# A change to a kernel

A Trainium2 kernel in raw Bass. Each change is traced through the code before it is run; then its result is given, and at the end why.

## The inputs

From the reference program:

~~~python
D_MODEL = 1024
BATCH = 1
SEQ = 256
DEPTH = 2
N_MEM = 256
D_FF = 2816
EPS = 1e-6
GLA_HEADS = 4
GLA_DK = D_MODEL // 2 // GLA_HEADS
GLA_DV = D_MODEL // GLA_HEADS
GLA_GATE_RANK = 16
GLA_GATE_TAU = 16.0
GLA_CHUNK = 64
MLA_HEADS = 8
MLA_Q_RANK = 384
MLA_KV_RANK = 256
MLA_NOPE = 128
MLA_ROPE = 64
MLA_DV = 128
ROPE_BASE = 10000.0
Q_BLOCK = 128
MEM_HEADS = 4
MEM_DH = 128
MEM_Q_WIDTH = MEM_HEADS * MEM_DH
MIX_WIDTH = D_MODEL + MEM_Q_WIDTH
GLA_WIDTHS = (GLA_HEADS * GLA_DK, GLA_HEADS * GLA_DK, GLA_HEADS * GLA_DV,
              GLA_GATE_RANK, GLA_HEADS * GLA_DV, MEM_Q_WIDTH)
GLA_IN = sum(GLA_WIDTHS)
GLA_SPLITS = tuple(int(c) for c in np.cumsum(GLA_WIDTHS)[:-1])
MLA_WIDTHS = (MLA_Q_RANK, MLA_KV_RANK, MLA_ROPE, MEM_Q_WIDTH)
MLA_IN = sum(MLA_WIDTHS)
MLA_SPLITS = tuple(int(c) for c in np.cumsum(MLA_WIDTHS)[:-1])
N_GLA = (DEPTH + 1) // 2
N_MLA = DEPTH // 2
DEPTH_2 = 1
D_MIX = D_MODEL
D_LRU = D_MIX // 2
LRU_HEADS = 8
CONV_WIDTH = 4
LRU_C = 8.0
def setup_inputs(seed=0):
    out = dict(first_inputs(seed))
    for name, value in second_inputs(seed + 1).items():
        if name != "x":
            out[name + "_2"] = value
    return out
def setup_inputs(seed=0):
    import zlib
    import numpy as np
    out = dict(_drawn_inputs(seed))
    spreads = {}
    factors = {'ffn1_norm': 3.083,
     'ffn2_norm': 3.936,
     'mem_norm': 7.709,
     'memq_norm': 8.0,
     'memk_norm': 8.0,
     'gla_out_norm': 4.093,
     'mla_q_norm': 8.0,
     'mla_kv_norm': 8.0,
     'mla_qn_norm': 8.0,
     'mla_qr_norm': 8.0,
     'mla_kn_norm': 8.0,
     'mla_kr_norm': 8.0,
     'norm1_g_2': 4.01,
     'conv_b_2': 3.542,
     'lru_ba_f_2': 29.041,
     'lru_bx_f_2': 27.014,
     'lru_ba_b_2': 33.028,
     'lru_bx_b_2': 21.443,
     'norm2_g_2': 4.974,
     'normf_g_2': 22.856}
    for name, (base, spread) in spreads.items():
        noise = np.random.default_rng([zlib.crc32(name.encode()), seed]).standard_normal(out[name].shape)
        drawn = base * np.exp(spread * noise) if base else spread * noise
        out[name] = __import__('jax').numpy.asarray(drawn.astype(out[name].dtype))
    for name, factor in factors.items():
        out[name] = (out[name] * factor).astype(out[name].dtype)
    return out
~~~

## The kernel

This version passes the check below. Parts that the changes do not touch are left out, as marked.

~~~python
from contextlib import ExitStack
import concourse.bass as bass
from concourse import mybir
import numpy as np
ALU = mybir.AluOpType
ACT = mybir.ActivationFunctionType
AX = mybir.AxisListType
F32 = mybir.dt.float32
F32R = mybir.dt.float32r
BF16 = mybir.dt.bfloat16
I32 = mybir.dt.int32
P = 128
D = 1024
KD = D // P
T = 256
TT = T // P
FF = 2816
EPS = 1e-6
HALF = 512
CW = 256
NCH = FF // CW
N_EVEN, N_ODD = (NCH + 1) // 2, NCH // 2
NFFN = 4
# ... lines 24 to 28 left out
MEMW = EH * EDH
CAT = (D + MEMW) // P
DL = 512
CT = DL // P
CONV = 4
LRU_C = 8.0
NE, CAP, FE = 16, 32, 2048
WIDES = 9
NJ = P // CAP
SLOT = 2048
# ... lines 39 to 52 left out
C_ID, C_ONES, C_BLK, C_ROT, C_CAUSAL, C_GMASK, C_IOTA, C_PIDX, C_EPS, C_MEAN = 0, 128, 256, 384, 512, 640, 768, 800, 801, 802
# ... lines 54 to 90 left out
def program(nc, A, out):
    ctx = ExitStack()
    with ctx:
        def sem(name):
            return ctx.enter_context(nc.semaphore(name))
# ... lines 96 to 99 left out
        bulk, bulk_at = place("bulk", 10 * SLOT + ARENA)
        keep, keep_at = place("keep", 52736 - 10 * SLOT - ARENA)
        wring = bulk[:, 0:10 * SLOT]
        arena = bulk[:, 10 * SLOT:]
# ... lines 104 to 112 left out
        xnT = words(KD * T).rearrange("p (k t) -> p k t", k=KD)
        ffnbuf = words(4 * 2 * CW)
        gate_sb = ffnbuf[:, 0:4 * CW].rearrange("p (b j t) -> p b j t", b=2, j=2)
        hid = ffnbuf[:, 4 * CW:8 * CW].rearrange("p (b j t) -> p b j t", b=2, j=2)
        memhat = words(KD * T).rearrange("p (k t) -> p k t", k=KD)
# ... lines 118 to 123 left out
        iota, pidx, epsc = cst[:, C_IOTA:C_IOTA + CAP], cst[:, C_PIDX:C_PIDX + 1], cst[:, C_EPS:C_EPS + 1]
        vec = words(NVA + NVB)
        lam8 = words(8)
        small = words(256)
        rrow = words(T)
        x = xnT.rearrange("p k t -> p (k t)").rearrange("p (t d) -> p t d", t=TT)
        sq = xn.rearrange("p t d -> p (t d)")
# ... lines 131 to 134 left out
        def hi(ap):
            n = 1
            for d in ap.shape[1:]:
                n *= d
            at = (bulk_at if ap.tensor.name == bulk.name else keep_at) + 4 * ap.offset
            key = (at, n)
            if key not in rounded:
                rounded[key] = nc.alloc_sbuf_tensor_at(f"part{at}", [P, n], F32R, offset=at)
            return bass.AP(rounded[key], 0, [[n, P]] + [list(d) for d in ap.ap[1:]])
        def as32(ap):
            return hi(ap).bitcast(F32)
# ... lines 146 to 151 left out
            return ps[:, b, :]
        ybank = ps[:, 4:8, :].rearrange("p (t h) n -> p t h n", t=TT)
        def yT(k):
            return ps[:, 4 + k // 2, (k % 2) * T:(k % 2 + 1) * T]
# ... lines 156 to 162 stand in the diff
        x_loaded = [sem("x_loaded0"), sem("x_loaded1")]
        mem_loaded = sem("mem_loaded")
        gate0_loaded = sem("gate0_loaded")
        alow_loaded = sem("alow_loaded")
        alow_high = sem("alow_high")
# ... lines 168 to 177 left out
        gu_used = sem("gu_used")
# ... lines 179 to 196 left out
        wout_used = sem("wout_used")
        tile_done = sem("tile_done")
        act_out = sem("act_out")
        dve_out = sem("dve_out")
        act_chain = sem("act_chain")
        dve_chain = sem("dve_chain")
# ... lines 203 to 210 left out
        r_done = sem("r_done")
# ... lines 212 to 214 left out
        gel_done = sem("gel_done")
# ... lines 216 to 242 left out
        lw_loaded = sem("lw_loaded")
        upad = sem("upad")
        conv_done = sem("conv_done")
        l_exp = sem("l_exp")
# ... lines 247 to 252 stand in the diff
        xn_low = sem("xn_low")
        r_max = sem("r_max")
        r_exp = sem("r_exp")
        r_aff = sem("r_aff")
# ... lines 257 to 276 left out
        def plan(name, bnk, eng):
            count[eng] += 1
            where[name] = (len(order), bnk, eng, count[eng])
            order.append(name)
        def done(name):
            return where[name][0] + 1
        def out_of(name):
            _, _, eng, n = where[name]
            return (act_out if eng == "act" else dve_out), n
        def tbank(name):
            return bank(where[name][1])
# ... lines 288 to 311 left out
        for nm in [f"q{h}" for h in range(GH)] + [f"k{h}" for h in range(GH)] + ["al"] + [f"la{h}" for h in range(GH)]:
            plan(nm, g % 8, alt[g % 2])
            g += 1
        for nm in [f"{w}{s}{t}" for w in "vr" for s in range(4) for t in range(TT)] + [f"qm0.{h}" for h in range(EH)]:
# ... lines 316 to 337 left out
        for i, nm in enumerate(["ncq", "nckv", "nkr"]):
# ... lines 339 to 342 left out
        for nms, eng in ([(f"qn{2 * pr}", f"qn{2 * pr + 1}", f"qr{pr}"), "both"] for pr in range(MH // 2)):
# ... lines 344 to 372 left out
        plan_heads("e1", EH)
        plan_heads("m", MH)
        g = 0
        for nm in [f"lx{i}" for i in range(CT)]:
# ... lines 377 to 383 stand in the diff
            for w in "ri":
# ... lines 385 to 397 stand in the diff
            plan(f"xr{i}", 4 + i, "act")
        plan("aft", 1, "dve")
        plan("slt", 2, "dve")
        prev, seen = {}, {}
# ... lines 402 to 406 left out
        WOUT2 = (2, 3, 0, 1)
        mix_slots = []
        for L in range(2):
            mix_slots += [(f"memkv{L}", i) for i in range(4)]
            if L == 0:
                mix_slots += [("gla", c) for c in (0, 256, 512, 768, 1024, 1280, 1536, 1792, 2064, 2320, 2576, 2832,
                                                   3088, 3344)]
            else:
                mix_slots += [("mla", (0, 256)), ("mla", (256, 256)), ("mla", (512, 192)), ("mla", (704, 256)),
# ... lines 416 to 422 stand in the diff
            if what.startswith("wout"):
                i = (*WOUT, WOUT2)[int(what[-1])].index(i)
                eng.wait_ge(wout_used, (0, CAT // 2, CAT)[("wout0", "wout1", "wout2").index(what)] + i + 1)
                return
            L = what[-1]
            if what.startswith("memkv"):
                task = (f"mk{L}.1", f"mk{L}.3", f"mv{L}.01", f"mv{L}.11")[i]
            elif what == "gla":
                j = n - slot_no[("gla", 0)]
                task = ("q1", "q3", "k1", "k3", "v01", "v11", "v21", "v31", "r01", "r11", "r21", "r31",
                        "qm0.1", "qm0.3")[j]
            elif what == "mla":
                task = {0: "cq1", 256: "ckv0", 512: "kr", 704: "qm1.1", 960: "qm1.3"}[i[0]]
            elif what == "uq":
                task = f"qr{i}"
# ... lines 438 to 449 stand in the diff
                L = int(what[-1])
# ... lines 451 to 463 stand in the diff
        for n, key in enumerate(mix_slots):
            so_far[n % MIX_SLOTS] += 16 * mix_dmas(key)
            landed.append(so_far[n % MIX_SLOTS])
# ... lines 467 to 479 stand in the diff
        def flat(ap):
            return ap.rearrange("p a b -> p (a b)")
        def v3(off, a, b):
            return view(off, a * b).rearrange("p (a b) -> p a b", a=a)
        xT_lo = v3(6160, KD, T)
        hid_lo = view(8208, 4 * CW).rearrange("p (b j t) -> p b j t", b=2, j=2)
# ... lines 486 to 511 left out
        gout = view(17792, GDV)
        resetm = memT.rearrange("p k t -> p (k t)")[:, 0:GH * T]
        cq, ckv, krt = v3(9216, 3, T), v3(9984, 2, T), view(10496, T)
        qn_T, qr_T = v3(10752, MH, T), v3(12800, MH // 2, T)
        kn_T = v3(13824, MH, T)
        rope_t = view(17424, 2 * T)
# ... lines 518 to 526 stand in the diff
        four = v3(11296, CT, T)
        fab = view(12320, 8 * T).rearrange("p (i t c) -> p i t c", i=CT, t=TT)
        fc = view(14368, NFOUR)
        lw = view(16252, 16 * P).rearrange("p (m c n) -> p m c n", m=4, c=CT)
        xn_hi = memhat.rearrange("p k t -> p (k t)").rearrange("p (t d) -> p t d", t=TT)
        esilu, ehid, ehT = [ffnbuf[:, i * HALF:(i + 1) * HALF] for i in range(3)]
# ... lines 533 to 549 left out
        def after(eng, used, f, c):
            if isinstance(c, int) and c < 2 and f != 2:
                if f:
                    eng.wait_ge(used, NCH * f)
            else:
                eng.wait_ge(used, NCH * f + c - 1)
# ... lines 556 to 558 left out
        def gu_landed(eng, f, c, b):
            before, k = filled(f, c, b)
            eng.wait_ge(gu_ready[b], 32 * (before + 1) - 16 * (b == 0) + k * 16)
        def dn_landed(eng, f, c, b):
            before, k = filled(f, c, b)
            eng.wait_ge(dn_ready[b], 16 * (before + 1) + k * 8)
        @block.sync
        def _(sp):
            def w8(w, c0, n):
                return w.rearrange("(k p) n -> p k n", p=P)[:, :, c0:c0 + n]
            def gu_loads(f, c, b):
# ... lines 570 to 572 left out
                if f % 2 and isinstance(c, int) and c == 1:
                    sp.wait_ge(wout_used, (3, CAT // 2 + 3)[f // 2])
                for i, w in enumerate((wg, wu)):
                    src = w.rearrange("(k p) n -> p k n", p=P)[:, :, bass.ds(c * CW, CW)]
                    landing = gate0_loaded if isinstance(c, int) and f == c == i == 0 else gu_ready[b]
                    sp.dma_start(slot(3 * b + i).rearrange("p (k n) -> p k n", k=KD), src).then_inc(landing, 16)
            def dn_load(f, c, b):
                wd = A[f"ffn{f % 2 + 1}_w_down"][f // 2]
                after(sp, dn_used, f, c)
                if f % 2 and isinstance(c, int) and c == 1:
                    sp.wait_ge(wout_used, (CAT // 2, CAT)[f // 2])
                src = wd.rearrange("(j p) n -> p j n", p=P)[:, bass.ds(c * 2, 2), :]
                sp.dma_start(slot(3 * b + 2).rearrange("p (j n) -> p j n", j=2), src).then_inc(dn_ready[b], 16)
# ... lines 586 to 588 left out
            def ffn_loads(f):
                p = PAR[f]
                if f == 0:
# ... lines 592 to 594 left out
                    sp.dma_start(mem_rows, A["mem"][0].rearrange("(t p) d -> p t d", p=P)).then_inc(mem_loaded, 16)
# ... lines 596 to 603 left out
            def mix_loads(n0, n1):
                for n in range(n0, n1):
                    key = mix_slots[n]
                    what, i = key
                    if n >= MIX_SLOTS:
                        mix_slot_free(sp, n - MIX_SLOTS)
                    s = mslot(key)
                    if what.startswith("memkv"):
                        dst, src = s.rearrange("p (k n) -> p k n", k=KD), w8(A["mem_w_kv"][int(what[-1])], i * CW, CW)
                    elif what == "gla":
                        dst, src = s.rearrange("p (k n) -> p k n", k=KD), w8(A["gla_w_in"][0], i, CW)
                    elif what == "mla":
                        dst, src = s.rearrange("p (k n) -> p k n", k=KD)[:, :, 0:i[1]], w8(A["mla_w_in"][0], i[0], i[1])
                        if i[1] < CW:
                            sp.dma_start(s.rearrange("p (k n) -> p k n", k=KD)[:, :, i[1]:CW],
                                         w8(A["mla_w_in"][0], i[0] + P, ROPE)).then_inc(mix_ready[n % MIX_SLOTS], 16)
                    elif what == "uq":
                        w = s[:, 0:3 * 384].rearrange("p (k n) -> p k n", k=3)
                        parts = [(w[:, :, h * NOPE:(h + 1) * NOPE], h * (NOPE + ROPE), NOPE) for h in range(2)]
                        parts += [(w[:, :, 2 * NOPE + h * ROPE:2 * NOPE + (h + 1) * ROPE], h * (NOPE + ROPE) + NOPE, ROPE)
                                  for h in range(2)]
                        for dst, c, width in parts[:-1]:
                            src = w8(A["mla_w_uq"][0], i * 384 + c, width)
                            sp.dma_start(dst, src).then_inc(mix_ready[n % MIX_SLOTS], 16)
                        dst, c, width = parts[-1]
                        src = w8(A["mla_w_uq"][0], i * 384 + c, width)
                    elif what == "ukv":
                        dst = s.rearrange("p (k n) -> p k n", k=2)
                        src = w8(A["mla_w_ukv"][0], i * D, D)
                    elif what == "win2":
                        dst, src = s.rearrange("p (k n) -> p k n", k=KD), w8(A["w_in_2"], i * CW, CW)
                    elif what == "wout2":
                        dst = s.rearrange("p (j n) -> p j n", j=2)
                        src = A["w_out_2"].rearrange("(c j p) n -> c p j n", p=P, j=2)[i]
                    else:
                        dst = s.rearrange("p (j n) -> p j n", j=2)
                        src = A["w_out"][int(what[-1])].rearrange("(c j p) n -> c p j n", p=P, j=2)[i]
                    sp.dma_start(dst, src).then_inc(mix_ready[n % MIX_SLOTS], 16)
            def expert_load(e, i, n):
# ... lines 643 to 648 left out
                sp.dma_start(wide(n % WIDES), src).then_inc(moe_ready[n % WIDES], 16)
            sp.dma_start(ident, A["const"][:, C_ID:C_ID + P]).then_inc(ident_loaded, 16)
            for t in range(TT):
                sp.dma_start(xn[:, t, :], A["x"][0][t * P:(t + 1) * P, :]).then_inc(x_loaded[t], 16)
            ffn_loads(0)
            mix_loads(0, NGLA)
            ffn_loads(1)
            ffn_loads(2)
# ... lines 657 to 673 stand in the diff
            with sp.Fori(0, 5) as q:
                for m in range(36):
                    sp.wait_ge(moe_used, 36 * q + 12 + m - WIDES + 1)
                    expert_load(3 * q + 1 + m // 12, m % 12, 12 + m)
            for t in range(TT):
                sp.wait_ge(out_done, t + 1)
                sp.dma_start(out[0][t * P:(t + 1) * P, :], xn[:, t, :]).then_inc(stored, 16)
            sp.wait_ge(stored, 16 * TT)
# ... lines 682 to 688 left out
        def y_waits(n):
            last = {1: (dn_used, NCH), 2: (wout_used, CAT // 2), 3: (dn_used, 2 * NCH), 4: (dn_used, 3 * NCH),
# ... lines 691 to 719 left out
        def parts_of(name):
            if name in ("ncq", "nckv", "nkr"):
                return {"ncq": ("cq0", "cq1", "cq2"), "nckv": ("ckv0", "ckv1"), "nkr": ("kr",)}[name]
            kind, p = name.split(".")
# ... lines 724 to 729 left out
        E_1 = ("e1", EH, False, D // P, 160, EH)
        M_1 = ("m", MH, True, 0, 96, 2 * EH)
        def stat(at, h, i):
            return small[:, at + 8 * h + i:at + 8 * h + i + 2]
# ... lines 734 to 742 stand in the diff
                if prev[name] is not None:
                    pe.wait_ge(*out_of(prev[name]))
            def end(ins):
                ins.then_inc(tile_done, 1)
# ... lines 747 to 751 left out
            def zero_y():
                for b in range(4, 8):
                    pe.matmul(bank(b), zero_bf[0:1, 0:P], zero_bf[0:1, :], start=True, stop=False,
                              skip_group_check=True)
            def ffn(f):
# ... lines 757 to 762 left out
                def gate_up_first(b):
                    if f:
                        pe.wait_ge(gu_split, NCH * f * 2 + 2)
                    for k in range(KD if f else 0):
                        if k % 2 == 0:
                            fed(n, k // 2)
                        for j in range(2):
                            for i in range(2):
                                y = ps[:, 2 * b + j, i * T:(i + 1) * T]
                                for m, (w_, x_) in enumerate(terms(b, i, j, k)):
                                    ins = pe.matmul(y, w_, x_, start=(k == i == m == 0), stop=(k == KD - 1 and m == 2),
                                                    skip_group_check=True)
                    for m in range(0 if f else 3):
                        for i in range(2):
                            pe.wait_ge((gu_hi, gu_hi, gu_split)[m], i + 1)
                            for k in range(KD):
# ... lines 779 to 783 left out
                                for j in range(2):
                                    w_, x_ = terms(b, i, j, k)[m]
                                    ins = pe.matmul(ps[:, 2 * b + j, i * T:(i + 1) * T], w_, x_, start=(k == i == m == 0),
                                                    stop=(k == KD - 1 and m == 2), skip_group_check=True)
                    ins.then_inc(gu_used, 1)
# ... lines 789 to 791 left out
                def gate_up(c, b):
                    if not (isinstance(c, int) and c < 2):
                        pe.wait_ge(gu_free, NCH * f + c - 1)
                    for j in range(2):
                        for i in range(2):
                            if j == 0:
                                pe.wait_ge(gu_split, (c + NCH * f) * 2 + i + 1)
# ... lines 799 to 802 left out
                    ins.then_inc(gu_used, 1)
                def down(c, b, first=False, last=False):
                    pe.wait_ge(dn_split, c + NCH * f + 1)
                    pe.wait_ge(hid_ready, c + NCH * f + 1)
                    w_l, w_h = [hi(s).rearrange("p (j n) -> p j n", j=2) for s in (slot(3 * b + 2), w_hi(f, b, 2))]
                    for d in range(KD):
                        for j in range(2):
                            wl, wh = [w[:, j, d * P:(d + 1) * P] for w in (w_l, w_h)]
# ... lines 811 to 830 left out
            def mem_turn():
                pe.wait_ge(r_done, 1)
# ... lines 833 to 848 left out
            def weights(key, k=KD):
                pe.wait_ge(mix_split, split_no[key] + 1)
                return [hi(s).rearrange("p (k n) -> p k n", k=k) for s in (mix_hi_part(key), mslot(key))]
            XNT, MEM = (hi(xnT), hi(xT_lo)), (hi(memH), hi(memT))
            def turned_split(name, w, c0, src):
                y = tbank(name)[:, 0:T]
                for k in range(KD):
                    w_h, w_l = w[0][:, k, c0:c0 + P], w[1][:, k, c0:c0 + P]
                    pe.matmul(y, w_h, src[0][:, k, :], start=(k == 0), stop=False)
                    pe.matmul(y, w_h, src[1][:, k, :], start=False, stop=False)
                    ins = pe.matmul(y, w_l, src[0][:, k, :], start=False, stop=(k == KD - 1))
                return ins
# ... lines 861 to 881 left out
            def piece(name):
                _, sq, _, vals, m, _ = pieces[piece_no[name]]
# ... lines 884 to 890 left out
            def heads(kind, scores, values, between=None):
                tag, n, causal_, _, _, before = kind
                for i in range(n + 3):
# ... lines 894 to 909 left out
                    if i >= 3:
# ... lines 911 to 913 left out
                        for mt in range(TT):
                            q0 = P if causal_ and mt else 0
                            ins = pe.matmul(tbank(f"{tag}.pv{h}")[:, q0:T], values[:, mt, h * P:(h + 1) * P],
                                            pT[:, h % 2, mt * T + q0:(mt + 1) * T], start=(mt == 0), stop=(mt == 1),
                                            skip_group_check=True)
# ... lines 919 to 933 left out
            def project_split(L, first, last):
                for n in range(first, last):
                    s = WOUT[L][n]
                    pe.wait_ge(cat_split, L * CAT // 2 + n + 1)
                    w = weights((f"wout{L}", s), 2)
                    for d in range(KD):
                        for j in range(2):
                            k = 2 * s + j
                            wh, wl = [part[:, j, d * P:(d + 1) * P] for part in w]
                            c_h, c_l = [hi(c)[:, k, :] for c in (catT_hi, catT)]
                            for m, (c_, w_) in enumerate(((c_h, wh), (c_l, wh), (c_h, wl))):
                                ins = pe.matmul(yT(d), w_, c_, start=(n == 0 and d % 2 == j == m == 0),
                                                stop=(n == CAT // 2 - 1 and j == 1 and m == 2), skip_group_check=True)
                        if n == CAT // 2 - 1 and d in (1, 3, 5):
                            ins.then_inc(y_bank, 1)
# ... lines 949 to 963 stand in the diff
            pe.wait_ge(ident_loaded, 16)
            for t in range(TT):
                pe.wait_ge(x_loaded[t], 16)
                for k in range(KD):
                    ins = pe.transpose(yT(k)[:, t * P:(t + 1) * P], xn[:, t, k * P:(k + 1) * P], ident)
# ... lines 969 to 973 left out
            for w, c0 in (("q", 0), ("k", 512)):
                for h in range(GH):
                    wt = weights(("gla", c0 + (h // 2) * CW))
# ... lines 977 to 991 left out
            for w, c0 in (("v", 1024), ("r", 2064)):
                for s in range(4):
                    wt = weights(("gla", c0 + s * CW))
# ... lines 995 to 997 left out
            for h in range(EH):
                wt = weights(("gla", 3088 + (h // 2) * CW))
# ... lines 1000 to 1015 left out
            for t in range(TT):
                pe.wait_ge(*out_of(f"kd{t}"))
                pe.wait_ge(*out_of(f"v3{t}"))
# ... lines 1019 to 1143 left out
            wl = [weights(("win2", i)) for i in range(2)]
            for k in range(KD):
                if k % 2 == 0:
                    fed(6, k // 2)
                for i in range(CT):
                    w_h, w_l = [part[:, k, (i % 2) * P:(i % 2 + 1) * P] for part in wl[i // 2]]
                    y = tbank(f"lx{i}")[:, 0:T]
                    pe.matmul(y, w_h, XNT[0][:, k, :], start=(k == 0), stop=False)
                    pe.matmul(y, w_h, XNT[1][:, k, :], start=False, stop=False)
                    ins = pe.matmul(y, w_l, XNT[0][:, k, :], start=False, stop=(k == KD - 1))
# ... lines 1154 to 1164 stand in the diff
                    for i in range(CT):
                        begin(f"l{w}{dr}{i}")
# ... lines 1167 to 1172 stand in the diff
                for t in range(TT):
                    begin(f"fa{i}{t}")
                    end(pe.matmul(tbank(f"fa{i}{t}")[:, 0:2 * P], four[:, i, t * P:(t + 1) * P], fc[:, 0:2 * P],
                                  start=True, stop=True))
            for i in range(CT):
                begin(f"fb{i}")
                pe.wait_ge(*out_of(f"fa{i}1"))
                for cs in range(2):
                    for t in range(TT):
                        at = 2 * P + (2 * cs + t) * T
# ... lines 1183 to 1189 stand in the diff
            for k in range(KD):
                if k % 2 == 0:
                    pe.wait_ge(x_ready, 4 * 7 + k // 2 + 1)
                for t in range(TT):
                    ins = pe.matmul(tbank("lo")[:, t * NE:(t + 1) * NE], xT[:, k, t * P:(t + 1) * P], rw[:, k, :],
                                    start=(k == t == 0), stop=(k == KD - 1), skip_group_check=True)
# ... lines 1196 to 1198 left out
            for t in range(TT):
                ins = pe.matmul(tbank("R7")[:, t:t + 1], sq[:, t * P:(t + 1) * P], mean[:, 0:1], start=(t == 0), stop=True,
                                skip_group_check=True)
# ... lines 1202 to 1229 left out
            def expert(e, n0, q):
# ... lines 1231 to 1274 left out
                for t in range(TT):
                    for h in range(2):
                        ins = pe.matmul(ybank[:, t, h, :], pe_T[:, t, :], eout[:, h, :], start=False, stop=False,
                                        skip_group_check=True)
# ... lines 1279 to 1288 left out
        def _(act):
# ... lines 1290 to 1303 left out
            def squares(b):
# ... lines 1305 to 1324 left out
            def split_mix(key):
                n = split_no[key]
                mslot_landed(act, key)
                if key in (("memkv0", 2), ("memkv1", 2)):
                    act.wait_ge(dn_used, (NCH, 3 * NCH)[key[0] == "memkv1"] - 1)
                if hi_before[n] is not None:
                    mix_slot_free(act, hi_before[n])
                act.activation(hi(mix_hi_part(key)), mslot(key), ACT.Copy).then_inc(mix_hi, 1)
            def split_ahead(key):
                after_next = SPLIT_AFTER.get(key)
                if after_next is not None:
                    split_mix(after_next)
# ... lines 1337 to 1379 left out
            def evac(name, dst, src=None, func=ACT.Copy, **kw):
                if where[name][2] != "act":
                    return
                act.wait_ge(tile_done, done(name))
                src = tbank(name)[:, 0:T] if src is None else src
                act.activation(dst, src, func, **kw).then_inc(act_out, 1)
# ... lines 1386 to 1398 left out
            def piece_squares(name):
                i = piece_no[name]
                _, sq, _, vals, _, _ = pieces[i]
# ... lines 1402 to 1522 left out
            def gla_squares():
                for t in range(TT):
                    for h in range(GH):
# ... lines 1526 to 1528 left out
                        act.activation(gt1[:, h, :], o_rows[:, t, h * GDV:(h + 1) * GDV], ACT.Square,
                                       accum_out=small[:, 32 + 4 * t + h:33 + 4 * t + h]).then_inc(go_ssq, 1)
                act.wait_ge(go_ssq, TT * GH)
                act.activation(small[:, 32:40], small[:, 32:40], ACT.Sqrt, bias=epsc, scale=1.0 / GDV).then_inc(go_ssq, 1)
            def cat_part(L, n, last):
                act.wait_ge(*out_of(last))
# ... lines 1535 to 1546 left out
            act.wait_ge(wout_used, 3)
# ... lines 1548 to 1603 left out
            act.wait_ge(wout_used, CAT // 2 + 1)
            split_gu(3, 0, 1)
            feed(5)
            ffn(3)
            feed(6)
            act.dma_start(fc, A["four"]).then_inc(four_loaded, 16)
# ... lines 1610 to 1623 stand in the diff
                    for i in range(CT):
                        evac(f"l{w}{dr}{i}", buf[:, i, :], func=ACT.Sigmoid, bias=vcol(f"{bias}_{'fb'[dr]}", i))
            act.wait_ge(lam_done, 1)
            for dr in range(2):
                r_, i_, a_, b_ = lru_bufs(dr)
                act.wait_ge(*out_of(f"lr{dr}3"))
# ... lines 1630 to 1632 left out
            for dr in range(2):
                r_, i_, a_, b_ = lru_bufs(dr)
                for i in range(CT):
                    ins = act.activation(r_[:, i, :], r_[:, i, :], ACT.Tanh, scale=lam8[:, 4 * dr + i:4 * dr + i + 1])
                ins.then_inc(l_exp, 1)
            for dr in range(2):
                r_, i_, a_, b_ = lru_bufs(dr)
# ... lines 1640 to 1646 stand in the diff
            for t in range(TT):
                ins = act.activation(aff[:, t, 0:NE], aff[:, t, 0:NE], ACT.Exp, bias=small[:, 40 + t:41 + t],
                                     accum_out=small[:, 42 + t:43 + t])
            ins.then_inc(r_exp, 1)
            for i in range(4):
                evac(f"xr{i}", x[:, i // 2, (i % 2) * HALF:(i % 2 + 1) * HALF], tbank(f"xr{i}"))
            act.wait_ge(r_done, NFFN + 2)
            for t in range(TT):
                act.wait_ge(*out_of(f"xr{2 * t + 1}"))
                act.activation(xn[:, t, :], x[:, t, :], ACT.Copy, scale=rcol[:, t:t + 1]).then_inc(xn_full, 1)
                act.wait_ge(xn_full, t + 1)
                act.activation(hi(xn_hi)[:, t, :], xn[:, t, :], ACT.Copy).then_inc(xn_high, 1)
            def expert(e, first):
# ... lines 1660 to 1662 left out
                act.activation(ehT, bank(0), ACT.Copy).then_inc(hT_ready, 1)
# ... lines 1664 to 1666 left out
                act.activation(eout[:, 0, :], bank(2), ACT.Copy).then_inc(eo_act, 1)
# ... lines 1668 to 1670 left out
            for t in range(TT):
# ... lines 1672 to 1675 left out
                act.activation(ssq, ssq, ACT.Sqrt, bias=epsc, scale=1.0 / D).then_inc(root_done, 1)
        @block.vector
        def _(dve):
# ... lines 1679 to 1708 left out
            def normed(n):
                inverse(n).then_inc(dve_out, 1)
                dve.wait_ge(*out_of(f"R{n}"))
                for b in range(4):
                    dve.tensor_tensor(xs[:, 2 * b:2 * b + 2, :], xT[:, 2 * b:2 * b + 2, :],
                                      rrow.unsqueeze(1).broadcast_to([P, 2, T]), ALU.mult).then_inc(xs_done, 1)
                for b in range(4):
                    low(n, b, xs)
            def split_gu(f, c, b):
                for i in range(2):
                    dve.wait_ge(gu_hi, (c + NCH * f) * 2 + i + 1)
                    dve.tensor_tensor(hi(slot(3 * b + i)), slot(3 * b + i), as32(w_hi(f, b, i)), ALU.subtract).then_inc(gu_split, 1)
            def split_dn(f, c, b):
                dve.wait_ge(dn_hi, c + NCH * f + 1)
                dve.tensor_tensor(hi(slot(3 * b + 2)), slot(3 * b + 2), as32(w_hi(f, b, 2)), ALU.subtract).then_inc(dn_split, 1)
# ... lines 1724 to 1731 left out
            def split_mix(key):
                dve.wait_ge(mix_hi, split_no[key] + 1)
                dve.tensor_tensor(hi(mslot(key)), mslot(key), as32(mix_hi_part(key)), ALU.subtract).then_inc(mix_split, 1)
            def split_ahead(key):
                after_next = SPLIT_AFTER.get(key)
                if after_next is not None:
                    split_mix(after_next)
            def split_cat(L, first, last):
                for n in range(first, last):
                    s = WOUT[L][n]
                    dve.wait_ge(cat_hi, L * CAT // 2 + n + 1)
# ... lines 1743 to 1810 left out
            def evac(name, dst, src=None):
                if where[name][2] != "dve":
                    return
                dve.wait_ge(tile_done, done(name))
                dve.tensor_copy(dst, tbank(name)[:, 0:T] if src is None else src).then_inc(dve_out, 1)
# ... lines 1816 to 1994 left out
            def squares(name):
                i = piece_no[name]
                _, sq_, _, vals, _, _ = pieces[i]
                for part in parts_of(name):
                    dve.wait_ge(*out_of(part))
                dve.wait_ge(tile_done, done(pieces[i - 2][0]))
# ... lines 2001 to 2018 left out
            def turn_k():
                dve.wait_ge(rope_loaded, 16)
                dve.wait_ge(tile_done, done("rkr"))
# ... lines 2022 to 2025 left out
            def turn_q(p):
# ... lines 2027 to 2029 left out
                dve.wait_ge(tile_done, done(f"rq{p}"))
# ... lines 2031 to 2075 left out
            for s in WOUT[1][:-2]:
                split_ahead(("wout1", s))
            split_gu(3, 0, 1)
            feed(5, 1.0)
            ffn(3)
            feed(6, 0.5)
# ... lines 2082 to 2098 stand in the diff
                for k in range(1, CONV):
                    ins = dve.scalar_tensor_tensor(out=c, in0=ul[:, i, k:k + T], scalar=vcol("conv_w", 4 * k + i), in1=c,
                                                   op0=ALU.mult, op1=ALU.add)
                    if k < CONV - 1:
# ... lines 2103 to 2135 stand in the diff
            dve.wait_ge(*out_of("R7"))
            dve.reciprocal(rcol, rcol).then_inc(r_done, 1)
            dve.wait_ge(r_done, NFFN + 2)
            dve.wait_ge(tile_done, done("lo"))
            for t in range(TT):
# ... lines 2141 to 2143 left out
            dve.tensor_reduce(small[:, 40:42], aff[:, :, 0:NE], AX.X, ALU.max, negate=True).then_inc(r_max, 1)
# ... lines 2145 to 2152 left out
            w_, src = work[0:NE, :], affT[0:NE, :]
# ... lines 2154 to 2160 left out
            dve.tensor_tensor(cums[0:NE, :], cums[0:NE, :], w_, ALU.mult).then_inc(r_slot, 1)
# ... lines 2162 to 2169 left out
            def expert(e, first):
# ... lines 2171 to 2178 left out
                dve.tensor_copy(flat(pe_T), bank(1)[:, 0:TT * P]).then_inc(peT_ready, 1)
# ... lines 2180 to 2198 left out
        def _(pool):
# ... lines 2200 to 2205 left out
            def split_mix(key):
                pool.wait_ge(mix_hi, split_no[key] + 1)
                pool.wait_ge(mix_split, split_no[key])
                pool.tensor_tensor(hi(mslot(key)), mslot(key), as32(mix_hi_part(key)), ALU.subtract).then_inc(mix_split, 1)
            def norm_sum(n):
# ... lines 2211 to 2213 left out
                pool.tensor_tensor(sq[:, 0:T], sq[:, 0:T], sq[:, T:2 * T], ALU.add).then_inc(sum_done, 1)
            def mem_gain(L):
# ... lines 2216 to 2219 left out
                pool.tensor_tensor(hi(memT), memT, as32(memH), ALU.subtract).then_inc(memT_done, 1)
# ... lines 2221 to 2226 left out
            pool.wait_ge(tile_done, done("mv0.11"))
# ... lines 2228 to 2308 left out
    host.update(const=constants(), rope=rope_constants(), four=fourier_constants(), vecs=vectors(host))
# ... lines 2310 to 2318 left out
~~~

## The check

Each version is built for the chip and then run in the instruction-level simulator with its race detector on. The run must end, and the outputs must be finite and agree with the reference within bounds. A version can fail by a data race, a semaphore race, a deadlock, NaN or inf, wrong values, a read of memory that it has not written, or a refusal by the build. The simulator fills memory that was never written with NaN and refuses most reads of bytes that still belong to an earlier tile.

## Change 1, to the kernel above

~~~diff
--- before.py
+++ after.py
@@ -156,7 +156,7 @@
         def slot(s):
             return wall[:, s * SLOT:(s + 1) * SLOT]
         def wide(b):
-            w = (1, 2, 0, 8, 6, 7, 3, 4, 5)[b]
+            w = (1, 2, 8, 7, 6, 3, 4, 0, 5)[b]
             return bulk[:, 2 * w * SLOT:2 * (w + 1) * SLOT]
         ident_loaded = sem("ident_loaded")
         const_loaded = sem("const_loaded")
@@ -247,6 +247,10 @@
         l_m2 = sem("l_m2")
         l_root = sem("l_root")
         l_ic = sem("l_ic")
+        late_loaded = [sem("late_loaded0"), sem("late_loaded1")]
+        four_low = sem("four_low")
+        lru_full = sem("lru_full")
+        lru_high = sem("lru_high")
         lru_out = sem("lru_out")
         xn_full = sem("xn_full")
         xn_high = sem("xn_high")
@@ -377,7 +381,7 @@
             plan(nm, g % 8, "dve")
             g += 1
         plan("R6", 7, "act")
-        for nm in [f"lg{i}" for i in range(CT)] + [f"fo{i}" for i in range(CT)]:
+        for nm in [f"lg{i}" for i in range(CT)] + ["fo0"]:
             plan(nm, g % 8, "dve")
             g += 1
         for dr in range(2):
@@ -385,13 +389,15 @@
                 for i in range(CT):
                     plan(f"l{w}{dr}{i}", g % 8, "act")
                     g += 1
+        for i in range(1, CT):
+            plan(f"fo{i}", g % 8, "dve")
+            g += 1
         for i in range(CT):
             for t in range(TT):
                 plan(f"fa{i}{t}", g % 8, "dve")
                 g += 1
         for i in range(CT):
-            plan(f"fb{i}", g % 8, "act")
-            g += 1
+            plan(f"fb{i}", i, "act")
         plan("lo", 0, "dve")
         plan("R7", 3, "act")
         for i in range(4):
@@ -416,7 +422,8 @@
                               ("mla", (960, 256))]
                 mix_slots += [("uq", i) for i in range(4)] + [("ukv", i) for i in range(2)]
             mix_slots += [(f"wout{L}", i) for i in WOUT[L]]
-        mix_slots += [("win2", i) for i in range(6)] + [("wout2", i) for i in WOUT2]
+        mix_slots += [("win2", i) for i in range(4)] + [("wout2", i) for i in WOUT2]
+        LATE = [("win2", 4), ("win2", 5)]
         slot_no = {k: n for n, k in enumerate(mix_slots)}
         def mix_slot_free(eng, n):
             what, i = mix_slots[n]
@@ -438,12 +445,12 @@
             elif what == "ukv":
                 task = f"mlv{i}1"
             else:
-                task = ("lx1", "lx3", "lg1", "lg3", "fo1", "fo3")[i]
+                task = ("lx1", "lx3", "lg1", "lg3")[i]
             eng.wait_ge(tile_done, done(task))
         split_no, hi_home, hi_before, last_at = {}, [], [], {}
-        for key in mix_slots:
+        for key in mix_slots[:-len(WOUT2)] + LATE + mix_slots[-len(WOUT2):]:
             what = key[0]
-            if what in ("uq", "ukv", "wout2"):
+            if what in ("uq", "ukv"):
                 continue
             i = len(split_no) % 3
             if what in ("wout0", "wout1"):
@@ -451,13 +458,15 @@
                 home = [("ring", 3 - 3 * L), ("ring", 4 - 3 * L), ("ring", 5 - 3 * L), ("arena", 13328), ("arena", 15376),
                         ("ring", 5 - 3 * L)][WOUT[L].index(key[1])]
             elif what == "win2":
-                home = ("ring", key[1] % 2)
+                home = [("ring", 0), ("ring", 1), ("arena", 0), ("arena", 2048), ("ring", 2), ("ring", 5)][key[1]]
+            elif what == "wout2":
+                home = [("squares", 0), ("arena", 4096), ("ring", 0), ("ring", 1)][WOUT2.index(key[1])]
             else:
                 home = ("ring", i if what in ("memkv1", "mla") else 3 + i)
             split_no[key] = len(hi_home)
             hi_home.append(home)
             hi_before.append(last_at.get(home))
-            last_at[home] = slot_no[key]
+            last_at[home] = slot_no.get(key)
         def mix_dmas(key):
             return 2 if key == ("mla", (512, 192)) else 4 if key[0] == "uq" else 1
         landed, so_far = [], [0] * MIX_SLOTS
@@ -467,13 +476,18 @@
         NGLA = slot_no[("wout0", WOUT[0][-1])] + 1
         NMLA = slot_no[("wout1", WOUT[1][-1])] + 1
         def mslot(key):
+            if key in LATE:
+                return slot(3 + LATE.index(key))
             return slot(FFN_SLOTS + slot_no[key] % MIX_SLOTS)
         def mslot_landed(eng, key):
+            if key in LATE:
+                eng.wait_ge(late_loaded[LATE.index(key)], 16)
+                return
             n = slot_no[key]
             eng.wait_ge(mix_ready[n % MIX_SLOTS], landed[n])
         def mix_hi_part(key):
             kind, i = hi_home[split_no[key]]
-            return slot(i) if kind == "ring" else view(i, SLOT)
+            return sq if kind == "squares" else slot(i) if kind == "ring" else view(i, SLOT)
         def view(off, n):
             assert off + n <= ARENA
             return arena[:, off:off + n]
@@ -518,9 +532,7 @@
         tmp = v3(16384, 2, HALF)
         mv_rows = ffnbuf.rearrange("p (t c) -> p t c", t=TT)
         mixT = v3(0, KD, T)
-        la_, lb_ = v3(2048, CT, T), v3(3072, CT, T)
-        hf, hb = v3(4096, CT, T), v3(5120, CT, T)
-        lr, li = v3(6160, CT, T), v3(7184, CT, T)
+        mixH = v3(2048, KD, T)
         ul = view(8208, CT * 260).rearrange("p (c t) -> p c t", c=CT)
         conv = v3(9248, CT, T)
         gel = v3(10272, CT, T)
@@ -657,17 +669,21 @@
             sp.dma_start(rope_t, A["rope"]).then_inc(rope_loaded, 16)
             mix_loads(NGLA, NMLA)
             ffn_loads(3)
-            mix_loads(NMLA, len(mix_slots))
+            mix_loads(NMLA, NMLA + 4)
+            sp.wait_ge(gu_used, NFFN * NCH)
+            for i, key in enumerate(LATE):
+                sp.dma_start(mslot(key).rearrange("p (k n) -> p k n", k=KD), w8(A["w_in_2"], key[1] * CW, CW)).then_inc(late_loaded[i], 16)
+            mix_loads(NMLA + 4, len(mix_slots))
             sp.wait_ge(dn_used, NFFN * NCH)
             for i in range(12):
+                if i == 0:
+                    sp.wait_ge(tile_done, done("fo3"))
                 if i == 2:
-                    sp.wait_ge(tile_done, done("fo3"))
+                    sp.wait_ge(tile_done, done("fb3"))
                 if i == 3:
-                    sp.wait_ge(tile_done, done("fb3"))
-                if i == 4:
-                    sp.wait_ge(lru_out, 1)
-                if i == 6:
-                    sp.wait_ge(wout_used, CAT + KD // 2)
+                    sp.wait_ge(lru_out, 2)
+                if i in (4, 5):
+                    sp.wait_ge(wout_used, CAT + (2, 4)[i - 4])
                 if i >= WIDES:
                     sp.wait_ge(moe_used, i - WIDES + 1)
                 expert_load(0, i, i)
@@ -734,9 +750,8 @@
         def head_scale(causal_):
             return float(NOPE + ROPE) ** -0.5 if causal_ else float(EDH) ** -0.5
         def lru_bufs(dr):
-            if dr == 0:
-                return lr, li, la_, lb_
-            return xnT[:, 0:CT, :], xnT[:, CT:KD, :], memhat[:, 0:CT, :], memhat[:, CT:KD, :]
+            r_i = (ffnbuf.rearrange("p (k t) -> p k t", k=KD), memhat)[dr]
+            return r_i[:, 0:CT, :], r_i[:, CT:KD, :], (mixH, mixT)[dr][:, 0:CT, :], (v3(8208, CT, T), conv)[dr]
         @block.tensor
         def _(pe):
             def begin(name):
@@ -949,15 +964,16 @@
                     ins.then_inc(wout_used, 1)
             def project_out():
                 for n, s in enumerate(WOUT2):
-                    if n == 2:
-                        pe.wait_ge(lru_out, 1)
-                    mslot_landed(pe, ("wout2", s))
-                    w = mslot(("wout2", s)).rearrange("p (j n) -> p j n", j=2)
+                    pe.wait_ge(*((four_low, 2 * n + 2) if n < 2 else (lru_out, n - 1)))
+                    w = weights(("wout2", s), 2)
                     for d in range(KD):
                         for j in range(2):
-                            ins = pe.matmul(yT(d), w[:, j, d * P:(d + 1) * P], mixT[:, 2 * s + j, :],
-                                            start=(n == 0 and d % 2 == j == 0), stop=(n == 3 and j == 1),
-                                            skip_group_check=True)
+                            k = 2 * s + j
+                            wh, wl = [part[:, j, d * P:(d + 1) * P] for part in w]
+                            m_h, m_l = [hi(part)[:, k, :] for part in (mixH, mixT)]
+                            for m, (m_, w_) in enumerate(((m_h, wh), (m_l, wh), (m_h, wl))):
+                                ins = pe.matmul(yT(d), w_, m_, start=(n == 0 and d % 2 == j == m == 0),
+                                                stop=(n == 3 and j == 1 and m == 2), skip_group_check=True)
                         if n == 3 and d in (1, 3, 5):
                             ins.then_inc(y_bank, 1)
                     ins.then_inc(wout_used, 1)
@@ -1154,11 +1170,13 @@
                     if k == KD - 1:
                         end(ins)
             end(mean_square(6, tbank("R6")))
-            for j, w in enumerate(("lg", "fo")):
-                for i in range(CT):
-                    wt = weights(("win2", 2 + 2 * j + i // 2))
-                    begin(f"{w}{i}")
-                    end(turned_split(f"{w}{i}", wt, (i % 2) * P, XNT))
+            def gate_or_four(w, i):
+                wt = weights(("win2", (2 if w == "lg" else 4) + i // 2))
+                begin(f"{w}{i}")
+                end(turned_split(f"{w}{i}", wt, (i % 2) * P, XNT))
+            for i in range(CT):
+                gate_or_four("lg", i)
+            gate_or_four("fo", 0)
             pe.wait_ge(lw_loaded, 16 * 8)
             for dr in range(2):
                 for j, w in enumerate("ri"):
@@ -1167,6 +1185,8 @@
                         pe.wait_ge(conv_done, i + 1)
                         end(pe.matmul(tbank(f"l{w}{dr}{i}")[:, 0:T], lw[:, 2 * dr + j, i, :], conv[:, i, :],
                                       start=True, stop=True))
+            for i in range(1, CT):
+                gate_or_four("fo", i)
             pe.wait_ge(four_loaded, 16)
             for i in range(CT):
                 pe.wait_ge(*out_of(f"fo{i}"))
@@ -1183,7 +1203,6 @@
                         ins = pe.matmul(tbank(f"fb{i}")[:, 0:T], fab[:, i, t, cs * P:(cs + 1) * P], fc[:, at:at + T],
                                         start=(cs == 0 and t == 0), stop=(cs == 1 and t == 1))
                 end(ins)
-            pe.wait_ge(*out_of("fb3"))
             project_out()
             pe.wait_ge(rwg_done, 1)
             begin("lo")
@@ -1610,14 +1629,12 @@
             act.dma_start(rw, A["w_router_2"].rearrange("(k p) e -> p k e", p=P)).then_inc(router_loaded, 16)
             act.dma_start(gain2, A["norm2_g_2"].rearrange("(p k) -> p k", k=KD)).then_inc(gain2_loaded, 16)
             act.dma_start(normf, A["normf_g_2"].partition_broadcast(P)).then_inc(normf_loaded, 16)
-            split_ahead(("win2", 0))
+            for i in range(2, 6):
+                split_mix(("win2", i))
+            act.activation(small[:, 46:47], epsc, ACT.Sqrt)
             evac("R6", rrow, func=ACT.Sqrt, bias=epsc)
-            split_ahead(("win2", 1))
-            for i in range(CT):
-                if i % 2 == 0:
-                    split_ahead(("win2", 2 + i // 2))
-                act.wait_ge(*out_of(f"lg{i}"))
-                act.activation(gel[:, i, :], gel[:, i, :], ACT.Gelu_apprx_tanh).then_inc(gel_done, 1)
+            for s in WOUT2[:3]:
+                split_mix(("wout2", s))
             for dr in range(2):
                 r_, i_, a_, b_ = lru_bufs(dr)
                 for w, buf, bias in (("r", r_, "ba"), ("i", i_, "bx")):
@@ -1640,7 +1657,14 @@
                 act.wait_ge(l_m2, dr + 1)
                 act.activation(b_, b_, ACT.Sqrt, scale=-1.0).then_inc(l_root, 1)
             for i in range(CT):
-                evac(f"fb{i}", mixT[:, CT + i, :])
+                act.wait_ge(*out_of(f"lg{i}"))
+                act.activation(gel[:, i, :], gel[:, i, :], ACT.Gelu_apprx_tanh).then_inc(gel_done, 1)
+            for i in range(CT):
+                evac(f"fb{i}", hi(mixH)[:, CT + i, :])
+            split_mix(("wout2", WOUT2[3]))
+            for h in range(2):
+                act.wait_ge(lru_full, h + 1)
+                act.activation(hi(mixH)[:, 2 * h:2 * h + 2, :], gel[:, 2 * h:2 * h + 2, :], ACT.Copy).then_inc(lru_high, 1)
             feed(7, late=False)
             evac("R7", rcol, tbank("R7")[:, 0:TT], ACT.Sqrt, bias=epsc)
             act.wait_ge(r_max, 1)
@@ -2082,17 +2106,7 @@
             def scaled(name, dst):
                 dve.wait_ge(tile_done, done(name))
                 dve.tensor_tensor(dst, tbank(name)[:, 0:T], rrow, ALU.mult).then_inc(dve_out, 1)
-            split_ahead(("win2", 0))
-            dve.wait_ge(*out_of("R6"))
-            dve.reciprocal(rrow, rrow).then_inc(r_done, 1)
-            dve.wait_ge(r_done, NFFN + 1)
-            for i in range(CT):
-                scaled(f"lx{i}", ul[:, i, 2:2 + T])
-            split_ahead(("win2", 1))
-            dve.wait_ge(upad, 2)
-            for i in range(CT):
-                if i % 2 == 0:
-                    split_ahead(("win2", 2 + i // 2))
+            def convolve(i):
                 dve.wait_ge(*out_of(f"lx{i}"))
                 c = conv[:, i, :]
                 link(dve.tensor_scalar(c, ul[:, i, 0:T], vcol("conv_w", i), vcol("conv_b", i), ALU.mult, ALU.add))
@@ -2103,33 +2117,70 @@
                         link(ins)
                     else:
                         ins.then_inc(conv_done, 1)
-                scaled(f"lg{i}", gel[:, i, :])
-            for i in range(CT):
-                scaled(f"fo{i}", four[:, i, :])
-            for i in range(CT):
-                for t in range(TT):
-                    evac(f"fa{i}{t}", fab[:, i, t, :])
-            for dr in range(2):
+            def four_lows(first, last):
+                for i in range(first, last):
+                    dve.wait_ge(*out_of(f"fb{i}"))
+                    dve.tensor_tensor(hi(mixT)[:, CT + i, :], tbank(f"fb{i}")[:, 0:T], as32(mixH)[:, CT + i, :],
+                                      ALU.subtract).then_inc(four_low, 1)
+            def one_minus_square(dr):
                 r_, i_, a_, b_ = lru_bufs(dr)
                 dve.wait_ge(l_exp, dr + 1)
+                if dr:
+                    dve.wait_ge(l_ic, 2)
                 link(dve.tensor_tensor(flat(b_), flat(a_), flat(a_), ALU.mult))
                 dve.scalar_tensor_tensor(out=flat(b_), in0=flat(b_), scalar=1.0, in1=flat(r_), op0=ALU.add,
                                          op1=ALU.mult).then_inc(l_m2, 1)
-            for dr in range(2):
+            def recurrence(dr):
                 r_, i_, a_, b_ = lru_bufs(dr)
-                h_ = (hf, hb)[dr]
                 dve.wait_ge(l_root, dr + 1)
                 dve.wait_ge(l_ic, dr + 1)
                 link(dve.tensor_tensor(flat(b_), flat(b_), flat(i_), ALU.mult))
                 for i in range(CT):
-                    o, a1, b1 = h_[:, i, :], a_[:, i, :], b_[:, i, :]
+                    o, a1, b1 = r_[:, i, :], a_[:, i, :], b_[:, i, :]
                     if dr:
                         o, a1, b1 = o[:, ::-1], a1[:, ::-1], b1[:, ::-1]
                     ins = dve.tensor_tensor_scan(o, a1, b1, 0.0, ALU.mult, ALU.add)
                 link(ins)
+            for i in range(2, 5):
+                split_mix(("win2", i))
+            dve.wait_ge(*out_of("R6"))
+            dve.reciprocal(rrow, rrow).then_inc(r_done, 1)
+            dve.wait_ge(r_done, NFFN + 1)
+            for i in range(CT):
+                scaled(f"lx{i}", ul[:, i, 2:2 + T])
+            dve.wait_ge(upad, 2)
+            for i in range(CT):
+                convolve(i)
+            for i in range(CT):
+                scaled(f"lg{i}", gel[:, i, :])
+            split_mix(("win2", 5))
+            scaled("fo0", four[:, 0, :])
+            for s in WOUT2[:2]:
+                split_mix(("wout2", s))
+            scaled("fo1", four[:, 1, :])
+            split_mix(("wout2", WOUT2[2]))
+            scaled("fo2", four[:, 2, :])
+            one_minus_square(0)
+            scaled("fo3", four[:, 3, :])
+            one_minus_square(1)
+            for i in range(CT):
+                for t in range(TT):
+                    evac(f"fa{i}{t}", fab[:, i, t, :])
+            four_lows(0, 2)
+            recurrence(0)
+            four_lows(2, 4)
+            recurrence(1)
+            hf, hb = lru_bufs(0)[0], lru_bufs(1)[0]
             link(dve.tensor_tensor(flat(hf), flat(hf), flat(hb), ALU.add))
             dve.wait_ge(gel_done, CT)
-            dve.tensor_tensor(flat(mixT[:, 0:CT, :]), flat(hf), flat(gel), ALU.mult).then_inc(lru_out, 1)
+            for h in range(2):
+                k = slice(2 * h, 2 * h + 2)
+                dve.tensor_tensor(gel[:, k, :], hf[:, k, :], gel[:, k, :], ALU.mult).then_inc(lru_full, 1)
+            for h in range(2):
+                k = slice(2 * h, 2 * h + 2)
+                dve.wait_ge(lru_high, h + 1)
+                dve.tensor_tensor(hi(mixT)[:, k, :], gel[:, k, :], as32(mixH)[:, k, :], ALU.subtract).then_inc(lru_out, 1)
+            split_mix(("wout2", WOUT2[3]))
             for b in range(4):
                 take(7, b, 1.0)
             dve.wait_ge(slots_clear, 1)
~~~

### Trace

1. Hunks in order.
- `wide`: expert buffer order becomes (1,2,8,7,6,3,4,0,5).
- New semaphores `late_loaded`, `four_low`, `lru_full`, `lru_high`.
- Tile plan: only `fo0` stays before the `l` tiles; `fo1..3` follow; `fb{i}` goes to bank i.
- `mix_slots` drops `win2` 4 and 5, which become `LATE`; `wout2` gains split numbers and hi homes (squares, arena 4096, ring 0, ring 1); `win2` homes change.
- `mslot`, `mslot_landed`, `mix_hi_part` handle LATE and squares.
- `mixH` at arena 2048 replaces `la_`/`lb_`; `hf`, `hb`, `lr`, `li` go.
- Sync queue: LATE loads after `gu_used`; new expert-load waits.
- `lru_bufs` remapped; `project_out` becomes three split products.
- Tensor, scalar and vector streams reordered; the `fb3` wait before `project_out` is removed.

2. Do the LATE loads overwrite live FFN weights? They go to slots 3 and 4 after `sp.wait_ge(gu_used, NFFN * NCH)`, which is 44. Each gate/up chunk increments once, so 44 means the last gate/up matmul has finished. Slots 3 and 4 are `slot(3 * b + i)` for b=1, i=0,1, hence gate/up only. Closed. The queue cannot stall there: `ffn_loads(3)` was issued first.

3. Hi homes of `win2` 4 and 5 are ring 2 and 5, the down-weight slots. The scalar engine writes them after `ffn(3)` and `feed(6)`. The body of `feed` is left out; it handles residual blocks fed by the finished y banks, so ordering after the last down product is taken from there. `hi_before` adds the wait for the last `wout1` user of ring 2. Nothing printed contradicts it.

4. Do split counts stay in order? The numbering loop visits ..., `win2` 0..3, LATE 4, 5, then `WOUT2` = 2,3,0,1. Scalar splits run `win2` 2..5, `WOUT2[:3]`, then `WOUT2[3]`. Vector splits run `win2` 2,3,4, then 5, then `WOUT2` 0,1, then 2, then 3. Both ascend, so `mix_hi >= split_no+1` and `mix_split >= split_no+1` name the right part. For ring 0, `hi_before` is `win2` 0, giving a wait on `lx1`; ring 1 gives `lx3`.

5. Homes by address. `win2` 2 takes arena 0..2048, `win2` 3 takes 2048..4096, and `wout2` index 1 takes 4096..6144; `xT_lo` begins at 6160. No overlap. The squares home is `sq`, TT*D = 2048 words, exactly one slot. Does its write hit the `R6` operand? `split_mix(("wout2", s))` follows `evac("R6", ...)`, which waits for `tile_done` of `R6`. The next squares come from `feed(7)`, whose input needs the n=3 products, after the n=0 read of `sq`.

6. Are `mixH`/`mixT` overwritten under `lg`? `a_` for dr 0 is `mixH[:, 0:CT]`, for dr 1 `mixT[:, 0:CT]`, over the hi parts of `win2` 3 and 2. The exponent writes come after `lr03` is evacuated, and the tensor engine issues `lr03` after `lg3`. The Trainium skill states that matmuls complete in program order, so `tile_done` for the later tile covers `lg3`.

7. `lru_bufs`: r and i for dr 0 are `ffnbuf` halves, 2048 words in KD by T; for dr 1 `memhat`. `xnT` is now free of them, which `fo1..3` need since they read `XNT` after the `l` tiles. b for dr 0 is 8208..9232 over `ul`; all convolutions precede it, through `l_exp`. b for dr 1 is `conv`: readers are the `l` matmuls and the integrator of `l_ic`. `if dr: dve.wait_ge(l_ic, 2)` stands before that write. The scan output now overwrites r; its last reader is `one_minus_square`, earlier on the same engine, with `l_m2` and `l_root` between. This one deserved care and it closes.

8. Banks. lx 0..3 use 0..3; lg use 4..7; `fo0` is bank 0; the 16 `l` tiles run g=9..24; fo1..3 use 1,2,3; fa use 4,5,6,7,0,1,2,3; fb use 0..3. The l tile in bank 0 at g=16 waits for `fo0` out of the vector engine, whose stream reaches `fo0` without needing any `l` tile. Does `project_out` enter banks 4..7 too early after losing the `fb3` wait? Their last tiles are `fa00..fa11`, all evacuated before `fa31`, and `begin("fb3")` waits for `fa31`. The old wait protected fb in banks 4..7, no longer there.

9. fb banks now have two readers: scalar `evac`, then vector `four_lows`. `begin("lo")` in bank 0 waits only for the scalar evacuation of `fb0`. Can it collide with the vector read? `project_out` at n=1 waits `four_low` 4, and it stands before `begin("lo")` on the tensor queue. Collision excluded, and likewise for bank 3 and `R7`.

10. Cycle check. Vector: fo1 needs the `l` tiles, which need scalar sigmoids, which follow three `wout2` hi splits. Those loads need lx1, lx3, lg1, none behind fo1. `l_exp` needs only scalar work. Vector evacuates `fa` after both `l_m2`; scalar then does roots, gelu, `fb`; vector follows with `four_lows`. Later `lru_full` 1,2 lead to `lru_high` 1,2, then `lru_out` 1,2. The scalar split of `WOUT2[3]` waits only for lx3 and its load, whose slot needs lg3. No loop.

11. `project_out`: n=0 has s=2, k=4,5, `four_low` 2; n=1 has k=6,7, `four_low` 4; n=2 has s=0, k=0,1, `lru_out` 1; n=3 has k=2,3, `lru_out` 2. Half h writes `2*h:2*h+2`, matching. Start is set only for n=0, even d, j=m=0. The Trainium skill says such a start clears bits over the whole bank, so the odd half then overwrites. Operands are all rounded views written as such.

12. Expert loads: i=0,1 cover slots 2..5 after fo3. i=2 is arena 12288..16384 (`fab`, `fc`, tail of `four`, start of `lw`) after fb3. i=3 is 8192..12288 (b buffers, `gel`) after `lru_out` 2, past the scalar read of `gel`. i=4 is 4096..8192 after n=1 used the 4096 home, by CAT+2. i=5..8 cover slots 6..9, 0, 1 and arena 0..4096 after CAT+4. All readers are finished.

13. The table-warming write to `small[:, 46:47]` touches a column no printed line uses; some other lines that use `small` are left out.

14. Weighing: the riskiest new access is vector writing `conv` as b for dr 1, closed by `dve.wait_ge(l_ic, 2)`; next the fb banks with two readers, closed by `four_low` 4. No printed line leaves an access unordered, a wait unmet or a value wrong. The forecast is a pass, with remaining doubt in the omitted `feed` and pool lines.

Verdict before the run: it passes the check (chance of passing: 84 in 100).

### Result

The version passed the check. It also gave the right result on a Trainium2 chip.

## Why change 1 passed

A near version failed with a data race:

~~~text
RaceCondition: Single-core race (core 0)
WRITE(bulk) without proper synchronization with prior op READ(bulk) which is Pool instruction #74, but this WRITE is only synchronized with Pool instructions through #72.
Prior Instruction I-10775 :  PL TensorTensor wait:S[act_out]>=117 out=[dt.float32@keep_set+9216:[[13952, 128], [1, 1024]]] in=[dt.float32@keep_set+9216:[[13952, 128], [1, 1024]], dt.float32@bulk_set+29728:[[38784, 128], [1, 1024]]] op=AluOpType.mult  update:S[l_ic]++1
[cut]
~~~

From that version to this one:

~~~diff
--- before.py
+++ after.py
@@ -2126,4 +2126,6 @@
                 r_, i_, a_, b_ = lru_bufs(dr)
                 dve.wait_ge(l_exp, dr + 1)
+                if dr:
+                    dve.wait_ge(l_ic, 2)
                 link(dve.tensor_tensor(flat(b_), flat(a_), flat(a_), ALU.mult))
                 dve.scalar_tensor_tensor(out=flat(b_), in0=flat(b_), scalar=1.0, in1=flat(r_), op0=ALU.add,
~~~

The most fragile place is the new home of `b_` for direction 1. `lru_bufs` now gives `(v3(8208, CT, T), conv)[dr]`, so `one_minus_square(1)` writes a*a over `conv`. Before the change, that `b_` was half of `memhat`.

A Pool instruction still reads `conv`. The message prints a `TensorTensor` multiply whose second input is bulk offset 29728. The arena starts at 10 × 2048 = 20480, and 29728 − 20480 = 9248, which is where `conv = v3(9248, CT, T)` starts. The instruction increments `l_ic`, so it is one of the two products of `i_` and `conv`. Which direction it belongs to is not printed; it is likely direction 1.

`dve.wait_ge(l_exp, dr + 1)` counts scalar work and does not cover these Pool products. The other wait on `l_ic`, in `recurrence`, comes after this write. The two added lines, `if dr:` and `dve.wait_ge(l_ic, 2)`, put both Pool products before the write.

Without them the checker reports a write to bulk ordered only through Pool #72, against a read by #74. The writing instruction is cut from the message; it is likely the vector multiply into `b_`. The rule comes from the message: an engine's write must be synchronized with another engine's earlier read of the same bytes. The Trainium skill agrees that engines run independently and meet only through semaphores.

The trace in hindsight. Step 7 decided it: it found the write of `b_` over `conv` and quoted the `l_ic` wait, and step 14 again named it the riskiest access. One phrase there is wrong: "the integrator of `l_ic`". The reader is a Pool `TensorTensor` with `op=AluOpType.mult`, a plain product. Step 10 is also too narrow where it says that `l_exp` "needs only scalar work": the scalar engine waits there on `tile_done` of the `l` tiles and on `lam_done`. The step also leaves the vector engine's new wait on Pool's `l_ic` out of the cycle check.

The other recounts hold: 44 `gu_used`, the bank list of step 8, `four_low` 2 and 4, and the arena ranges of step 12.

Steps 3, 5 and 13 leaned on left-out lines: `feed`, and other users of `small`. The simulator pass reports no fault there on that run, and the chip run gave the right result. The bank reuse after dropping the `fb3` wait, and the cycle check of step 10, are settled for the simulator the same way.

To carry over. When a change moves a scratch buffer onto one that held an operand, list every engine that still reads the old contents, Pool included, and check that a wait or an explicit drain ahead of the first new write covers those reads, such as a wait on a semaphore those readers increment, directly or through another engine; a later wait does not.
